# A change to a kernel

A Trainium2 kernel in Tile. Each change is traced through the code before it is run; then its result is given, and at the end why.

## The inputs

From the reference program:

~~~python
D_MODEL = 1024
BATCH = 1
SEQ = 1024
DEPTH = 2
CTX_LEN = 256
GRID_W = 64
HEAD_DIM = 64
D_MIX = D_MODEL
D_LRU = D_MIX // 2
LRU_BLOCKS = D_LRU // HEAD_DIM
LRU_BLOCK = D_LRU // LRU_BLOCKS
LRU_CONV_W = 4
LRU_PAD = (2, 1)
LRU_C = 8.0
GA_HEADS = D_MIX // 4 // HEAD_DIM
GA_KV = GA_HEADS // 2
WA_HEADS = D_MIX // 4 // HEAD_DIM
WA_KV = WA_HEADS // 2
WINDOW = 128
Q_BLOCK = 128
D_FF = 2816
FFN_CONV_W = 3
FFN_PAD = (1, 1)
ROPE_BASE = 10000.0
EPS = 1e-6
NEG_INF = -1e30
ATTN_SCALE = HEAD_DIM ** -0.5
IN_SPLITS = (D_LRU, D_LRU, GA_HEADS * HEAD_DIM, GA_KV * HEAD_DIM, GA_KV * HEAD_DIM,
             WA_HEADS * HEAD_DIM, WA_KV * HEAD_DIM, WA_KV * HEAD_DIM)
D_IN = sum(IN_SPLITS)
kernel_name = "hymba_style_rglru_gqa_swa_convffn_dit"
_drawn_inputs = setup_inputs
def setup_inputs(seed: int = 0) -> dict:
    key = jax.random.key(seed)
    ks = jax.random.split(key, 26)
    f32 = jnp.float32
    def nrm(k, shape, s):
        return jax.random.normal(k, shape, f32) * s
    u = jax.random.uniform(ks[12], (DEPTH, 2, D_LRU), f32, 0.9, 0.999)
    a0 = u ** (1.0 / LRU_C)
    lam = jnp.log(a0) - jnp.log1p(-a0)
    return {
        "x": nrm(ks[0], (BATCH, SEQ, D_MODEL), 1.0),
        "c": nrm(ks[1], (BATCH, D_MODEL), 1.0),
        "ctx": nrm(ks[2], (BATCH, CTX_LEN, D_MODEL), 1.0),
        "c_ctx": nrm(ks[3], (D_MODEL,), 1.0),
        "w_mod": nrm(ks[4], (DEPTH, D_MODEL, 6 * D_MODEL), 0.5 * D_MODEL ** -0.5),
        "b_mod": nrm(ks[5], (DEPTH, 6 * D_MODEL), 0.02),
        "norm1_g": 1.0 + nrm(ks[6], (DEPTH, D_MODEL), 0.05),
        "w_in": nrm(ks[7], (DEPTH, D_MODEL, D_IN), D_MODEL ** -0.5),
        "lru_conv_w": nrm(ks[8], (DEPTH, LRU_CONV_W, D_LRU), LRU_CONV_W ** -0.5),
        "lru_conv_b": nrm(ks[9], (DEPTH, D_LRU), 0.01),
        "lru_w_a": nrm(ks[10], (DEPTH, 2, LRU_BLOCKS, LRU_BLOCK, LRU_BLOCK), LRU_BLOCK ** -0.5),
        "lru_b_a": nrm(ks[11], (DEPTH, 2, D_LRU), 0.01),
        "lru_w_x": nrm(ks[13], (DEPTH, 2, LRU_BLOCKS, LRU_BLOCK, LRU_BLOCK), LRU_BLOCK ** -0.5),
        "lru_b_x": nrm(ks[14], (DEPTH, 2, D_LRU), 0.01),
        "lru_lam": lam,
        "ga_q_norm_g": 1.0 + nrm(ks[15], (DEPTH, HEAD_DIM), 0.05),
        "ga_k_norm_g": 1.0 + nrm(ks[16], (DEPTH, HEAD_DIM), 0.05),
        "wa_sink": nrm(ks[17], (DEPTH, WA_HEADS), 0.5),
        "w_out": nrm(ks[18], (DEPTH, D_MIX, D_MODEL), D_MIX ** -0.5),
        "norm2_g": 1.0 + nrm(ks[19], (DEPTH, D_MODEL), 0.05),
        "w_up": nrm(ks[20], (DEPTH, D_MODEL, 2 * D_FF), D_MODEL ** -0.5),
        "ffn_conv_w": nrm(ks[21], (DEPTH, FFN_CONV_W, 2 * D_FF), FFN_CONV_W ** -0.5),
        "ffn_conv_b": nrm(ks[22], (DEPTH, 2 * D_FF), 0.01),
        "w_down": nrm(ks[23], (DEPTH, D_FF, D_MODEL), D_FF ** -0.5),
        "final_norm_g": 1.0 + nrm(ks[24], (D_MODEL,), 0.05),
    }
def setup_inputs(seed=0):
    import zlib
    import numpy as np
    out = dict(_drawn_inputs(seed))
    spreads = {}
    factors = {'lru_b_a': 45.345,
     'lru_b_x': 24.375,
     'ga_q_norm_g': 8.0,
     'ga_k_norm_g': 8.0,
     'wa_sink': 64.0,
     'norm2_g': 3.007,
     'ffn_conv_b': 8.0}
    for name, (base, spread) in spreads.items():
        noise = np.random.default_rng([zlib.crc32(name.encode()), seed]).standard_normal(out[name].shape)
        drawn = base * np.exp(spread * noise) if base else spread * noise
        out[name] = jnp.asarray(drawn.astype(out[name].dtype))
    for name, factor in factors.items():
        out[name] = (out[name] * factor).astype(out[name].dtype)
    return out
~~~

## The kernel

This version passes the check below. Parts that the changes do not touch are left out, as marked.

~~~python
import math
from contextlib import ExitStack
import numpy as np
import concourse.bass as bass
import concourse.tile as tile
from concourse import mybir
F32 = mybir.dt.float32
F32R = mybir.dt.float32r
BF16 = mybir.dt.bfloat16
AF = mybir.ActivationFunctionType
OP = mybir.AluOpType
AX = mybir.AxisListType
P = 128
D = 1024
KT = D // P
SEQ = 1024
CTX = 256
TOK = SEQ + CTX
DEPTH = 2
HD = 64
DFF = 2816
NH = DFF // P
EPS = 1e-6
CHUNKS = {"c": (0, CTX), "A": (CTX, 512), "B": (CTX + 512, 512), "B0": (CTX + 512, 256), "B1": (CTX + 768, 256)}
PAD = 1288
PC, PL = 2, 260
NROW = 116
O_N1, O_N2, O_CW, O_CB, O_BA, O_BX, O_LAM, O_BM, O_FG = 0, 8, 16, 32, 36, 44, 52, 60, 108
SB0 = 16640
SB_END = 229368
class Region:
    def __init__(self, b, base, size):
        self.b, self.base, self.size, self.at = b, base, size, 0
    def take(self, name, shape, dtype=F32):
        t = self.b.sb(name, shape, dtype, self.base + self.at)
        n = int(np.prod(shape[1:])) * (2 if dtype == BF16 else 4)
# ... lines 37 to 42 stand in the diff
        self.n = 0
        self.ps_i = {}
    def sb(self, name, shape, dtype, off):
        self.n += 1
        return self.nc.alloc_sbuf_tensor_at(f"{name}_{self.n}", list(shape), dtype, offset=off).ap()
    def bank(self, ring):
        i = self.ps_i.get(ring, 0)
        self.ps_i[ring] = i + 1
        return self.banks[ring[i % len(ring)]]
    def act(self, out, in_, func=AF.Copy, **kw):
        return self.nc.scalar.activation(out, in_, func, **kw)
    def mm(self, out, lhsT, rhs, start, stop):
        return self.nc.tensor.matmul(out, lhsT, rhs, start=start, stop=stop)
    def tr(self, out, in_, n=P):
        return self.nc.tensor.transpose(out, in_, self.ident[:n, :n])
    def stt(self, out, in0, scalar, in1, op0, op1, eng=None):
        return (eng or self.nc.vector).scalar_tensor_tensor(out, in0, scalar, in1, op0=op0, op1=op1)
    def split(self, hi, lo, src, pool_lo=False):
        self.act(hi, src)
        if pool_lo:
            self.nc.gpsimd.tensor_tensor(lo, src, hi.bitcast(F32), op=OP.subtract)
        else:
            self.nc.vector.tensor_sub(lo, src, hi.bitcast(F32))
    def gemm(self, out, terms):
        n = len(terms) * 3
        i = 0
        for (wh, wl), (xh, xl) in terms:
            for a, b in ((wh, xh), (wh, xl), (wl, xh)):
                self.mm(out, a, b, i == 0, i == n - 1)
                i += 1
    def layout(self):
        at = SB0
        def reg(size):
            nonlocal at
            r = Region(self, at, size)
            at += size
# ... lines 79 to 90 stand in the diff
        if off is None:
            off = self.W0 + (self.w_i % 6) * 4096
            self.w_i += 1
        return self.sb("w", [P, 1024], F32R, off)
    def rawslot(self):
        t = self.sb("raw", [P, 1024], F32, self.R0 + (self.r_i % 2) * 4096)
        self.r_i += 1
        return t
    def weight(self, src, kk, n, offs=(None, None), pool_lo=True):
        raw = self.rawslot()
        self.nc.sync.dma_start(raw.rearrange("p (k n) -> p k n", k=kk), src)
        hi, lo = self.wslot(offs[0]), self.wslot(offs[1])
        self.split(hi, lo, raw, pool_lo=pool_lo)
        return hi.rearrange("p (k n) -> p k n", k=kk), lo.rearrange("p (k n) -> p k n", k=kk)
    def xtile(self, k, ch):
        if ch == "c":
            t = self.sb("ac", [P, 2, CTX], F32R, self.A0 + (32 + k) * 2048)
            return t[:, 0], t[:, 1]
        i = (0 if ch == "A" else 16) + 2 * k
        return tuple(self.sb("a", [P, 512], F32R, self.A0 + (i + j) * 2048) for j in range(2))
    def xlo(self, k, ch):
        if ch == "c":
            return self.A0 + (32 + k) * 2048 + 1024
        return self.A0 + ((0 if ch == "A" else 16) + 2 * k + 1) * 2048
    def new_x(self, chunks):
        return {ch: [self.xtile(k, ch) for k in range(KT)] for ch in chunks}
    def constants(self):
        nc, io, rc = self.nc, self.io, self.rc
        cst = self.sb("cst", [P, 516 + 128], F32, self.X0)
        nc.sync.dma_start(cst, io["cst"])
        self.ident = rc.take("ident", [P, P])
        nc.vector.tensor_copy(self.ident, cst[:, 0:128])
        self.identb = rc.take("identb", [P, P], BF16)
        nc.vector.tensor_copy(self.identb, cst[:, 0:128])
        self.masks = rc.take("masks", [P, 4, P], BF16)
        nc.vector.tensor_copy(self.masks.rearrange("p a b -> p (a b)"), cst[:, 128:640])
        self.bm = rc.take("bm", [P, 4])
        nc.vector.tensor_copy(self.bm, cst[:, 640:644])
        self.ones = rc.take("ones", [P, 1])
        nc.vector.memset(self.ones, 1.0)
        self.ones32 = rc.take("ones32", [P, 32])
        nc.vector.memset(self.ones32, 1.0)
        self.epsc = rc.take("epsc", [P, 1])
        nc.vector.memset(self.epsc, EPS)
        self.rope_at = rc.base + rc.at
        rc.take("rope", [P, 8, 2, HD])
        self.pcol = [rc.take("pcol", [P, NROW]) for _ in range(DEPTH)]
        self.fcol = [rc.take("fcol", [P, 4, 44]) for _ in range(DEPTH)]
        self.mod = [rc.take("mod", [P, 6, 2, KT]) for _ in range(DEPTH)]
        self.gs = [rc.take("gs", [P, 2, 2, KT]) for _ in range(DEPTH)]
        self.cond = rc.take("cond", [P, KT, 32])
        self.lcol = rc.take("lcol", [P, DEPTH, 4, 8])
        self.qkg = [rc.take("qkg", [P, 2, HD]) for _ in range(DEPTH)]
        self.sink = [rc.take("sink", [P, 4]) for _ in range(DEPTH)]
        self.small = [rc.take("small", [P, 60]) for _ in range(4)]
        self.mt = [rc.take("mt", [P, 32]) for _ in range(3)]
    def load_x(self, ch):
        nc, io = self.nc, self.io
        c0, n = CHUNKS[ch]
# ... lines 150 to 165 left out
    def htiles(self):
        return [self.sb("h", [P, TOK], F32, self.H0 + k * 5120) for k in range(KT)]
# ... lines 168 to 171 left out
    def params_early(self):
        nc, io = self.nc, self.io
# ... lines 174 to 176 left out
        ps = self.bank((6,))
# ... lines 178 to 180 left out
    def params_load(self, l, o):
        nc, io = self.nc, self.io
        ra = self.sb("ra", [NROW, P], F32, o)
        rows = [(io["norm1_g"][l], O_N1, 8), (io["norm2_g"][l], O_N2, 8),
# ... lines 185 to 203 left out
        ps = self.bank((4,))
        self.tr(ps[:, :NROW], ra, NROW)
        self.act(self.pcol[l], ps[:, :NROW])
        ps = self.bank((5,))
# ... lines 208 to 235 left out
    def mod_step(self, l, step, raw=None):
        nc = self.nc
        j, k = divmod(step, KT)
        if raw is None:
            raw = self.rawslot()
# ... lines 241 to 251 left out
        ps = self.bank((6,))
# ... lines 253 to 264 left out
    def mod_rows(self, l, js, width, bufs):
        nc = self.nc
        pc = self.pcol[l]
        todo, raws = [], {}
        for j in js:
            cs = range(2 if j < 2 or l < DEPTH - 1 else 1)
            w = width // len(cs)
            todo += [(j, cs, w, c0, k) for c0 in range(0, D, w) for k in range(KT)]
        def load(i):
            if i >= len(todo):
                return
            j, cs, w, c0, k = todo[i]
            raws[i] = self.sb("mraw", [P, w], F32, bufs[i % len(bufs)])
            nc.sync.dma_start(raws[i], self.io["w_mod"][l][k * P:(k + 1) * P, j * D + c0:j * D + c0 + w])
        for i in range(len(bufs)):
            load(i)
        for i, (j, cs, w, c0, k) in enumerate(todo):
            yield
            raw = raws.pop(i)
            if k == 0:
                acc = [self.sb("macc", [P, w], F32, self.rope_at + 4 * w * c) for c in cs]
            for c in cs:
                col = self.cond[:, k, c:c + 1]
                if k == 0:
                    nc.vector.tensor_scalar(acc[c], raw, col, None, op0=OP.mult)
                else:
                    self.stt(acc[c], raw, col, acc[c], OP.mult, OP.add)
            load(i + len(bufs))
            if k < KT - 1:
                continue
            yield
            yield
            ng = w // P
            ps = self.bank((7,))
            for c in cs:
                for g in range(4):
                    o = (g % ng) * P
                    nc.tensor.matmul(ps[32 * g:32 * g + 32, c * P:(c + 1) * P], self.ones32,
                                     acc[c][:, o:o + P], start=True, stop=True, tile_position=(0, 32 * g))
            s = self.sb("ms", [P, 256], F32, self.rope_at)[:, :P * len(cs)]
            nc.vector.tensor_copy(s, ps[:, :P * len(cs)])
            yield
            ps = self.bank((7,))
            n0 = c0 // P
            for c in cs:
                self.tr(ps[:, c * P:(c + 1) * P], s[:, c * P:(c + 1) * P])
            for c in cs:
                v = ps[:, c * P:(c + 1) * P].rearrange("p (g r) -> p r g", g=4)[:, 0, :ng]
                m = self.mod[l][:, j, c, n0:n0 + ng]
                nc.vector.tensor_tensor(m, v, pc[:, O_BM + 8 * j + n0:O_BM + 8 * j + n0 + ng], op=OP.add)
                if j in (1, 4):
                    q = (O_N1 if j == 1 else O_N2) + n0
                    self.stt(self.gs[l][:, j // 4, c, n0:n0 + ng], m, 1.0, pc[:, q:q + ng], OP.add, OP.mult)
    def mod_fill(self):
        for s in (*range(16, 32), *range(40, 48)):
            self.mod_step(0, s, self.sb("mraw", [P, 1024], F32, self.X0 + 35872) if s < 32 else None)
            yield
    def rstd_from(self, out, v, t):
# ... lines 323 to 325 left out
        nc.vector.tensor_tensor(t, out, out, op=OP.mult)
        nc.vector.tensor_tensor(t, t, v, op=OP.mult)
        nc.vector.tensor_scalar(t, t, -0.5, 1.5, op0=OP.mult, op1=OP.add)
        nc.vector.tensor_tensor(out, out, t, op=OP.mult)
    def stats_add(self, ch, k):
        nc = self.nc
        c0, n = CHUNKS[ch]
        src = self.h[k][:, c0:c0 + n]
        if k < 2:
            acc = self.sb("acc", [P, n], F32, self.T0 + 2048 * k)
# ... lines 336 to 342 stand in the diff
            else:
                nc.vector.tensor_add(self.acc[0], self.acc[0], sq)
            if k == 6:
                nc.vector.tensor_add(self.acc[0], self.acc[0], self.acc[1])
    def stats_fin(self, ch):
        nc = self.nc
        n = CHUNKS[ch][1]
        nb = n // P
        ps = self.bank((6,))
        for b in range(nb):
            self.mm(ps[:, b:b + 1], self.acc[0][:, b * P:(b + 1) * P], self.ones, True, True)
        s = self.small[{"A": 0, "B": 1, "c": 2, "B0": 1, "B1": 2}[ch]]
        v, y, t = s[:, 0:nb], s[:, 8:8 + nb], s[:, 16:16 + nb]
# ... lines 356 to 368 stand in the diff
            self.stt(t, self.h[k][:, c0:c0 + n], self.gs[l][:, w, c, k:k + 1], bc[:, :n], OP.mult, OP.mult)
            hi, lo = x[k]
            if k in (2, 5):
                self.act(t, t, AF.Identity, bias=sh)
                self.act(hi, t)
                nc.gpsimd.tensor_tensor(lo, t, hi.bitcast(F32), op=OP.subtract)
                continue
            self.act(hi, t, AF.Identity, bias=sh)
            self.stt(lo, t, sh, hi.bitcast(F32), OP.add, OP.subtract)
    def stats(self, ch):
        for k in range(KT):
            self.stats_add(ch, k)
        return self.stats_fin(ch)
    def norm(self, l, w, ch, x):
        self.norm_apply(l, w, ch, x, self.stats(ch))
    def load_bd(self, l):
# ... lines 385 to 387 left out
        for a, name in ((0, "lru_w_a"), (1, "lru_w_x")):
            for o in range(2):
                for d in range(2):
                    src = self.io[name][l, d].rearrange("(t o) c e -> o c t e", o=2)[o]
                    nc.sync.dma_start(bd[64 * o:64 * o + 64, a, d, :, 64 * o:64 * o + 64], src)
        self.bd = bd
    def proj(self, l, i, ch, x, w, ring):
        n = CHUNKS[ch][1]
        ps = self.bank(ring)
        self.gemm(ps[:, :n], [((w[0][:, k], w[1][:, k]), x[ch][k]) for k in range(KT)])
        return i, ch, ps[:, :n]
    def lru_evac(self, l, i, ch, ps):
        ct, gate = divmod(i, 2)
        c0, n = CHUNKS[ch]
        if not gate:
            r = self.lru_raw(ct)
            p0 = PC if ch == "c" else PL + c0 - CTX
            self.act(r[:, p0:p0 + n], ps)
        else:
            self.act(self.lru_gate(ct)[:, c0:c0 + n], ps, AF.Gelu_apprx_tanh)
    def lslot(self, i, w=TOK):
        return self.sb("lru", [P, w], F32, self.X0 + i * 5120 + (32 if i else 0))
    def lru_raw(self, ct):
        if ct not in self.raws:
            r = self.raws[ct] = self.lslot(0, PAD)
            for a, b in ((0, 2), (258, 260), (1284, 1286)):
                self.nc.gpsimd.memset(r[:, a:b], 0.0)
        return self.raws[ct]
# ... lines 416 to 419 left out
    def lru_conv(self, l, ct):
        pc = self.pcol[l]
        r = self.raws[ct]
        u = self.lslot(1)
        cw = lambda i: pc[:, O_CW + 4 * i + ct:O_CW + 4 * i + ct + 1]
        for p0, c0, n in ((PC, 0, CTX), (PL, CTX, SEQ)):
            self.act(u[:, c0:c0 + n], r[:, p0:p0 + n], AF.Identity, bias=pc[:, O_CB + ct:O_CB + ct + 1],
                     scale=cw(2))
# ... lines 428 to 430 left out
    def lru(self, l, ct, u):
# ... lines 432 to 434 left out
        for d in range(2):
            j = 4 * d + ct
            A, B, C = (self.lslot(3 + (self.lru_i + q) % 4) for q in range(3))
# ... lines 438 to 462 left out
        c0 = 0 if l < DEPTH - 1 else CTX
# ... lines 464 to 468 left out
    def lru_weight(self, l, i, pool_lo=True):
# ... lines 470 to 474 left out
    def in_proj(self, l, x, wc, fillers):
        nc, io = self.nc, self.io
        need = l < DEPTH - 1
        win = io["w_in"][l].rearrange("(k p) n -> p k n", p=P)
        self.raws, self.gates, self.ya, self.lru_i = {}, {}, {}, 0
# ... lines 480 to 486 left out
        def load(grp):
            ex = {1: (self.X0, self.X0 + 35872), 3: (self.X0 + 10240, self.X0 + 14336)}
            wp[grp] = [self.weight(win[:, 4 * q:4 * q + 4, 1024 + 256 * grp:1280 + 256 * grp], 4, 256,
                                   ex[grp] if q and grp in ex else (None, None), pool_lo=grp != 1)
                       for q in range(2)]
        done = set()
        for ct in range(4):
            for i in (2 * ct, 2 * ct + 1):
# ... lines 495 to 498 left out
                for ch in ("A", "B", "c"):
                    if ch == "c" and i % 2 and not need:
                        continue
                    for i2 in ((0, 1, 2) if (i, ch) == (0, "A") else (i,)):
                        if (i2, ch) not in done:
                            done.add((i2, ch))
                            ps = self.proj(l, i2, ch, x, wc[i2], (i2,) if (i, ch) == (0, "A") else (3, 0, 1, 2))
                            if (ct, i2) == (0, 2):
                                late = ps
# ... lines 508 to 524 left out
        self.gk, self.gv = hs(6, [P, 10, P]), hs(7, [P, 10, P])
        for grp in range(4):
# ... lines 527 to 530 left out
            for tt in range(10):
# ... lines 532 to 537 left out
                for k in range(KT):
                    ah, al = (z[:, o:o + P] for z in x[ch][k])
                    wh, wl = (z[:, k % 4] for z in wp[grp][k // 4])
# ... lines 541 to 558 left out
        for _ in fillers:
            pass
    def rms_heads(self, l):
# ... lines 562 to 568 left out
        for i, (x, nh, o, n) in enumerate(sets):
            m = n * nh
            sq = self.sb("sq", [P, 512], F32, self.RT + 2048 * (i % self.RN))
# ... lines 572 to 590 left out
    def apply_rope(self, xs, nh):
        nc = self.nc
        i = 0
        for x, t, n in xs:
# ... lines 595 to 598 left out
            bc = lambda z, w: z.unsqueeze(2).to_broadcast([P, n, nh, w])
# ... lines 600 to 630 left out
        return self.sb("t2", [P, 512], dtype, self.TT + 2048 * (self.t2_i % 2))
    def prologue(self, l, kind, g, q, ctxq, unit):
# ... lines 633 to 641 left out
        for b in range(2):
            tt = b if ctxq else 2 + 2 * q + b
# ... lines 644 to 647 left out
        ps = self.bank((6, 7))
# ... lines 649 to 657 left out
        mt = self.mt[i]
        nkb = 1 if ctxq else 3 if not win else 2
        for h in range(2):
            for b in range(2):
# ... lines 662 to 666 left out
                else:
                    j = 2 * q + b
                    lo, hi = max(j - 1, 0), min(j + 1, 7)
# ... lines 670 to 696 left out
        ps = self.bank((6, 7))
# ... lines 698 to 702 left out
    def main(self, l, kind, g, q, ctxq, unit, mix, tick):
# ... lines 704 to 719 left out
        late = []
# ... lines 721 to 754 left out
        for _ in self.pend:
            pass
        self.pend = self.finish(kind, g, q, ctxq, O, late, mix)
    def finish(self, kind, g, q, ctxq, O, late, mix):
# ... lines 759 to 773 left out
        ch, o = ("c", 0) if ctxq else ("A", q * 256) if q < 2 else ("B", (q - 2) * 256)
        hi, lo = mix[ch][k]
# ... lines 776 to 790 left out
        self.units = []
# ... lines 792 to 802 left out
    def prep_all(self, l):
        for un in self.units:
# ... lines 805 to 809 left out
            unit = {"kv": self.kvs[idx]}
# ... lines 811 to 814 left out
    def attention(self, l, mix):
        units = self.units
        self.RT, self.RN = self.A0 + 30 * 2048, 2
        side = iter(())
        steps = 9
        def tick(left):
            i = self.cur
            next(side, None)
            if self.ready >= min(i + 3, len(units)):
                return
            need = (i + 2 - self.ready) * steps - self.done
            if i + 2 < len(units) and units[i + 1][:2] != units[i][:2]:
                need += 4
            for _ in range(max(2, -(-need // (left + 1)))):
                if self.ready >= min(i + 3, len(units)):
                    return
                r = self.ready
                with self.tc.high_priority(200):
                    next(self.preps, None)
                self.done = 0 if self.ready > r else self.done + 1
        self.done = 0
        for i, un in enumerate(units):
            self.cur = i
            while self.ready <= i:
                next(self.preps)
                self.done = 0
            self.main(l, *un, self.state[i], mix, tick)
            if i < 4:
                self.mix_lru(l, i, mix)
            if i == 4:
                side = self.load_window(l)
            if i == len(units) // 2 - 3:
                for _ in side:
                    pass
        for _ in self.pend:
            pass
    def mix_lru(self, l, ct, mix):
        for ch in mix:
            c0, n = CHUNKS[ch]
            hi, lo = mix[ch][ct]
            self.split(hi, lo, self.ya[ct][:, c0:c0 + n])
    def load_window(self, l):
# ... lines 857 to 864 left out
        nc.sync.dma_start(self.wq[0][:, q0:], self.wsp[0, q0:5].rearrange("t p n -> p t n"))
        nc.sync.dma_start(self.wq[1], self.wsp[0, 5:].rearrange("t p n -> p t n"))
        yield
        for w in ((self.wk[:, 2:6], 2, 4), (self.wk[:, 6:10], 6, 4)):
            self.apply_rope([w], 2)
            yield
        for t, n in ((2, 2), (4, 1), (5, 2), (7, 2), (9, 1)):
            self.apply_rope([(self.wq[t // 5][:, t % 5:t % 5 + n], t, n)], 4)
            yield
    def out_proj(self, l, mix, chunks):
# ... lines 875 to 880 stand in the diff
        def one(n, ch, w):
            c0, m = CHUNKS[ch]
            ps = self.bank((0, 1, 2, 3))[:, :m]
# ... lines 884 to 894 stand in the diff
                next(rows, None)
# ... lines 896 to 1003 stand in the diff
        t0 = c0 // P - 2
        fg = self.pcol[0]
        hg = []
        for k in range(KT):
            self.stats_add(ch, k)
            t = self.sb("hg", [P, 512], F32, self.A0 + 2048 * (k + (0 if ch == "A" else 8)) + (1024 if ch == "B1" else 0))
            t = t[:, :n]
            self.act(t, self.h[k][:, c0:c0 + n], AF.Copy, scale=fg[:, O_FG + k:O_FG + k + 1])
            hg.append(t)
        out = [self.sb("ot", [P, D], F32, self.A0 + 2048 * (16 + 2 * (t0 + b))) for b in range(n // P)]
        for half in range(2):
            for b in range(n // P):
                ps = self.bank((4, 5, 7))
                for q in range(4):
                    self.tr(ps[:, q * P:(q + 1) * P], hg[4 * half + q][:, b * P:(b + 1) * P])
                self.act(out[b][:, half * 512:half * 512 + 512], ps)
        y = self.stats_fin(ch)
        for b in range(n // P):
            o = out[b]
            nc.vector.tensor_scalar(o, o, y[:, b:b + 1], None, op0=OP.mult)
            r0 = c0 - CTX + b * P
            nc.sync.dma_start(self.io["out"][0, r0:r0 + P, :], o)
    def build(self, ctx):
        tc, nc, io = self.tc, self.nc, self.io
        pp = ctx.enter_context(tc.tile_pool(name="ps", bufs=1, space=bass.MemoryType.PSUM))
# ... lines 1029 to 1041 stand in the diff
        for k in range(KT):
            self.stats_add("A", k)
        loads = self.params_load(0, self.X0 + 4608)
        for s in range(16):
            next(loads, None)
            next(loads, None)
            if s == 7:
                for _ in loads:
                    pass
            self.mod_step(0, s, self.sb("mraw", [P, 1024], F32, self.X0 + 8704 + 4096 * (s % 5)))
            if s == 8:
                y = self.stats_fin("A")
            if s == 7:
                self.lru_cols(0)
        first = self.first_weights(0)
        x = self.new_x(("A", "B", "c"))
        self.norm_apply(0, 0, "A", x["A"], y)
        self.load_x("B")
        self.norm(0, 0, "B", x["B"])
        self.load_x("c")
        self.norm(0, 0, "c", x["c"])
        self.load_rope()
        for l in range(DEPTH):
            need = l < DEPTH - 1
            chunks = ("A", "B", "c") if need else ("A", "B")
            if l:
                first = self.first_weights(l)
# ... lines 1069 to 1079 stand in the diff
                self.load_rope()
            else:
                last(lambda ch: self.final(ch))
def host_constants():
    cst = np.zeros((P, 644), np.float32)
    cst[:, :128] = np.eye(P, dtype=np.float32)
    r, c = np.meshgrid(np.arange(P), np.arange(P), indexing="ij")
    neg = np.float32(-1e30)
    cst[:, 128:256] = np.where(c > r, neg, np.float32(0))
    cst[:, 256:512] = neg
# ... lines 1090 to 1093 left out
    t = np.arange(SEQ)
# ... lines 1095 to 1099 left out
_INS = ["x", "c", "ctx", "c_ctx", "w_mod", "b_mod", "norm1_g", "w_in", "lru_conv_w", "lru_conv_b", "lru_w_a",
        "lru_b_a", "lru_w_x", "lru_b_x", "lru_lam", "ga_q_norm_g", "ga_k_norm_g", "wa_sink", "w_out", "norm2_g",
        "w_up", "ffn_conv_w", "ffn_conv_b", "w_down", "final_norm_g"]
def kernel(**inputs):
# ... lines 1104 to 1106 left out
    arrays, io = {}, {}
    for name, a in [(n, inputs[n]) for n in _INS] + list(host_constants().items()):
        a = np.ascontiguousarray(a)
        arrays[f"in_{name}"] = a
        io[name] = nc.dram_tensor(f"in_{name}", a.shape, mybir.dt.from_np(a.dtype), kind="ExternalInput").ap()
    io["out"] = nc.dram_tensor("out_0", (1, SEQ, D), F32, kind="ExternalOutput").ap()
    with tile.TileContext(nc) as tc, ExitStack() as ctx:
        Builder(tc, io).build(ctx)
    r = run_bass_kernel_spmd(nc, [arrays], core_ids=[0])
    return r.results[0]["out_0"]
~~~

## The check

Each version is built for the chip and then run in the instruction-level simulator with its race detector on. The run must end, and the outputs must be finite and agree with the reference within bounds. A version can fail by a data race, a semaphore race, a deadlock, NaN or inf, wrong values, a read of memory that it has not written, or a refusal by the build. The simulator fills memory that was never written with NaN and refuses most reads of bytes that still belong to an earlier tile. Tile gives a tile its slot at its first write; tiles of one tag take their slots in the order in which the code first writes them, while other ready work may be reordered; a deadlock over slots is found when the kernel is built.

## Change 1, to the kernel above

~~~diff
--- before.py
+++ after.py
@@ -37,6 +37,208 @@
         self.at += (n + 31) // 32 * 32
         assert self.at <= self.size, (name, self.at, self.size)
         return t
+class UpProj:
+    RING = (0, 1, 2, 3, 4, 5, 6)
+    def __init__(self, b, l, chunks):
+        self.b, self.l = b, l
+        self.cs = "c" in chunks
+        S = lambda i: b.A0 + 16384 * i
+        two = lambda i: [(S(i) + 4096 * k, S(i) + 4096 * k + 2048) for k in range(4)]
+        at = {"11": two(0), "21": two(1), "t3": two(2), "t2": two(3), "22": two(7),
+              "t1": [(S(6) + 2048 * k, S(5) + 2048 * k) for k in range(4)],
+              "t4": [(S(6) + 8192 + 2048 * k, S(5) + 8192 + 2048 * k) for k in range(4)]}
+        self.x = {n: [tuple(b.sb("x" + n, [P, 512], F32R, o) for o in os) for os in v] for n, v in at.items()}
+        self.f = {n: [b.sb("x" + n, [P, 512], F32, os[1]) for os in v] for n, v in at.items()}
+        self.xc = [b.xtile(k, "c") for k in range(KT)]
+        self.units = [b.W0 + 4096 * (i - 4) for i in range(10)]
+        if not self.cs:
+            self.units += [S(4) + 4096 * i for i in range(4)]
+        self.u = 4
+        self.w = {}
+        self.late = []
+        self.wup = b.io["w_up"][l].rearrange("(k p) n -> p k n", p=P)
+        b.ps_i.pop(self.RING, None)
+        o = S(8)
+        self.fr = [b.sb("fr", [P, PAD], F32, o + 5152 * j) for j in range(2)]
+        self.cv = [b.sb("cv", [P, PAD], F32, o + 5152 * (2 + j)) for j in range(2)]
+        self.p1 = [b.sb("p1", [P, 512], F32, o + 5152 * 4 + 2048 * j) for j in range(2)]
+    def norm(self, ch):
+        b, nc, l = self.b, self.b.nc, self.l
+        ahead = self.ahead() if ch == "B" else iter(())
+        for k in range(KT):
+            b.stats_add(ch, k)
+        next(ahead, None)
+        y = b.stats_fin(ch)
+        next(ahead, None)
+        if ch == "c":
+            return b.norm_apply(l, 1, ch, self.xc, y)
+        c0, n = CHUNKS[ch]
+        bc = b.rstd_rows(ch, y)
+        for _ in ahead:
+            pass
+        sh = lambda k: b.mod[l][:, 3, 0, k:k + 1]
+        def scaled(t, k):
+            b.stt(t, b.h[k][:, c0:c0 + n], b.gs[l][:, 1, 0, k:k + 1], bc, OP.mult, OP.mult)
+        def both(name, k, t, s):
+            hi, lo = self.x[name][k]
+            b.act(hi, t, AF.Identity, bias=s)
+            b.stt(lo, t, s, hi.bitcast(F32), OP.add, OP.subtract)
+        f = self.f
+        if ch == "A":
+            for k in range(KT):
+                t = f["t1"][k] if k < 4 else f["t4"][k - 4]
+                scaled(t, k)
+                both("11" if k < 4 else "21", k % 4, t, sh(k))
+            return
+        d = b.mt[2][:, 16:20]
+        nc.vector.tensor_tensor(d, b.mod[l][:, 3, 0, 4:8], b.mod[l][:, 3, 0, 0:4], op=OP.subtract)
+        for k in range(4):
+            t1, t2, t3, t4, x2 = (f[q][k] for q in ("t1", "t2", "t3", "t4", "22"))
+            scaled(t3, k)
+            nc.vector.tensor_tensor(t1, t3, t1, op=OP.subtract)
+            scaled(x2, k + 4)
+            b.stt(t2, x2, sh(k + 4), t1, OP.add, OP.subtract)
+            b.stt(t3, x2, d[:, k:k + 1], t3, OP.add, OP.subtract)
+            b.stt(t4, t4, sh(k + 4), t2, OP.add, OP.subtract)
+            both("22", k, x2, sh(k + 4))
+            for t in ("t2", "t3", "t4", "t1"):
+                hi, lo = self.x[t][k]
+                b.split(hi, lo, f[t][k], pool_lo=t in ("t1", "t4"))
+    def unit(self):
+        o = self.units[self.u % len(self.units)]
+        self.u += 1
+        return o
+    def load(self, j, z, k0, k1, o):
+        t = z * NH + j
+        raw = self.b.sb("wr", [P, k1 - k0, P], F32, o)
+        self.b.nc.sync.dma_start(raw, self.wup[:, k0:k1, t * P:(t + 1) * P])
+        return raw
+    def pair(self, k, o, oh):
+        return [self.b.sb("w", [P, k, P], F32R, q) for q in (oh, o)]
+    def plain(self, j, z):
+        k0 = 0 if z == 0 or self.cs else 4
+        o = self.unit()
+        oh = self.unit() if k0 == 0 else o + 2048
+        raw = self.load(j, z, k0, 8, o)
+        hi, lo = self.pair(8 - k0, o, oh)
+        self.b.split(hi, lo, raw, pool_lo=True)
+        for k in range(k0 // 4, 2):
+            q = 4 * k - k0
+            self.w[j, "gv"[z] + str(k + 1)] = hi[:, q:q + 4], lo[:, q:q + 4]
+    def sums_g(self, j):
+        o = self.unit()
+        self.sg = self.load(j, 0, 0, 8, o), o, self.unit()
+    def sums_v(self, j):
+        b, nc = self.b, self.b.nc
+        o = self.unit()
+        v, oh = self.load(j, 1, 0, 8, o), self.unit()
+        g, og, ogh = self.sg
+        tt = lambda e, out, x, y, op: e.tensor_tensor(out, x, y, op=op)
+        tt(nc.vector, v[:, 4:], v[:, :4], v[:, 4:], OP.add)
+        tt(nc.gpsimd, v[:, :4], g[:, :4], v[:, :4], OP.subtract)
+        tt(nc.vector, g[:, :4], v[:, 4:], g[:, :4], OP.subtract)
+        tt(nc.gpsimd, g[:, 4:], g[:, 4:], g[:, :4], OP.subtract)
+        for raw, r, h, names in ((g, og, ogh, ("s2", "s4")), (v, o, oh, ("s3", "s1"))):
+            hi, lo = self.pair(8, r, h)
+            b.split(hi, lo, raw, pool_lo=True)
+            for q, n in enumerate(names):
+                self.w[j, n] = hi[:, 4 * q:4 * q + 4], lo[:, 4 * q:4 * q + 4]
+    def mm(self, j, w, x):
+        ps = self.b.bank(self.RING)
+        wh, wl = self.w[j, w]
+        self.b.gemm(ps, [((wh[:, k], wl[:, k]), self.x[x][k]) for k in range(4)])
+        return ps
+    def context(self, j, z):
+        if not self.cs:
+            return lambda: None
+        ps = self.b.bank(self.RING)[:, :256]
+        self.b.gemm(ps, [((wh[:, k], wl[:, k]), self.xc[4 * q + k])
+                         for q in range(2) for wh, wl in (self.w[j, "gv"[z] + str(q + 1)],) for k in range(4)])
+        return lambda: self.b.act(self.fr[z][:, PC:PC + 256], ps)
+    WHAT = {1: ("g1", "11"), 2: ("g2", "21"), 6: ("s2", "t2"), 3: ("s4", "22"), 7: ("s3", "t3"), 4: ("v2", "t4"),
+            5: ("s1", "t1")}
+    def part(self, j, n):
+        b, nc = self.b, self.b.nc
+        w, x = self.WHAT[n]
+        ps = b.bank(self.RING)
+        wh, wl = self.w[j, w]
+        b.gemm(ps, [((wh[:, k], wl[:, k]), self.x[x][k]) for k in range(4)])
+        gA, gB = (self.fr[0][:, PL + 512 * i:PL + 512 * i + 512] for i in range(2))
+        vA, vB = (self.fr[1][:, PL + 512 * i:PL + 512 * i + 512] for i in range(2))
+        u = self.p1[j % 2]
+        def take():
+            add = lambda out, y: nc.vector.tensor_tensor(out, ps, y, op=OP.add)
+            if n == 1:
+                b.act(u, ps)
+            elif n == 5:
+                add(gB, gB)
+                add(vB, vB)
+            else:
+                add(*{2: (gA, u), 6: (u, u), 3: (gB, u), 7: (vB, u), 4: (vA, vB)}[n])
+        return take
+    def ahead(self):
+        for j, n in ((0, 1), (1, 1), (0, 2), (1, 2)):
+            self.late.append(self.context(0, n - 1) if self.cs and j else self.part(j, n))
+            yield
+    def early(self):
+        self.plain(0, 0)
+        self.plain(0, 1)
+        if not self.cs:
+            self.plain(1, 0)
+    def conv(self, j, z):
+        b, fc = self.b, self.b.fcol[self.l]
+        a0, a1 = (PC if self.cs else PL), PL + SEQ
+        t = z * NH + j
+        c, r = self.cv[z], self.fr[z]
+        b.act(c[:, a0:a1], r[:, a0:a1], AF.Identity, scale=fc[:, 1, t:t + 1], bias=fc[:, 3, t:t + 1])
+        b.stt(c[:, a0:a1], r[:, a0 - 1:a1 - 1], fc[:, 0, t:t + 1], c[:, a0:a1], OP.mult, OP.add)
+        b.stt(c[:, a0:a1], r[:, a0 + 1:a1 + 1], fc[:, 2, t:t + 1], c[:, a0:a1], OP.mult, OP.add)
+        if z == 0:
+            return b.act(c[:, a0:a1], c[:, a0:a1], AF.Silu)
+        g = self.cv[0]
+        b.nc.vector.tensor_mul(g[:, a0:a1], g[:, a0:a1], c[:, a0:a1])
+        b.nc.sync.dma_start(b.ysp[j][:, a0 - PC:a1 - PC], g[:, a0:a1])
+    def run(self, fillers):
+        b = self.b
+        for r in self.fr:
+            for p, q in ((0, 2), (258, 260), (1284, 1286)):
+                b.nc.gpsimd.memset(r[:, p:q], 0.0)
+        def fill(n):
+            for _ in range(n):
+                next(fillers, None)
+        for take in self.late:
+            take()
+        for j in range(NH):
+            if j > (0 if self.cs else 1):
+                self.part(j, 1)()
+                self.context(j, 0)()
+                self.part(j, 2)()
+            if j:
+                self.plain(j, 1)
+            if (self.cs or j) and j < NH - 1:
+                self.plain(j + 1, 0)
+            if j == 0:
+                self.sums_g(0)
+                self.sums_v(0)
+            if j < NH - 1:
+                self.sums_g(j + 1)
+            fill(2)
+            self.part(j, 6)()
+            self.part(j, 3)()
+            if 0 < j < NH - 1:
+                self.sums_v(j + 1)
+            fill(2)
+            self.part(j, 7)()
+            self.part(j, 4)()
+            if j == 0:
+                self.sums_v(1)
+            else:
+                self.context(j, 1)()
+            fill(2)
+            self.part(j, 5)()
+            fill(2)
+            self.conv(j, 0)
+            self.conv(j, 1)
 class Builder:
     def __init__(self, tc, io):
         self.tc, self.nc, self.io = tc, tc.nc, io
@@ -79,12 +281,11 @@
             return r
         self.rc = reg(15840)
         self.A0 = at; at += 40 * 2048
+        self.X0 = at; at += 8 * 5152
+        self.R0 = at; at += 2 * 4096
         self.H0 = at; at += 8 * 5120
         self.W0 = at; at += 6 * 4096
-        self.R0 = at; at += 2 * 4096
-        self.X0 = at
-        self.XS = SB_END - at
-        assert self.XS >= 8 * 5152, self.XS
+        assert at <= SB_END, at
         self.w_i = 0
         self.r_i = 0
     def wslot(self, off=None):
@@ -336,7 +537,7 @@
             self.act(acc, src, AF.Square)
             self.acc = [acc] if k == 0 else self.acc + [acc]
         else:
-            sq = self.sb("sq", [P, n], F32, self.T0 + 2048 * (2 + k % 3))
+            sq = self.sb("sq", [P, n], F32, self.T0 + 2048 * (2 + k % self.TN))
             self.act(sq, src, AF.Square)
             if k in (3, 5):
                 nc.gpsimd.tensor_tensor(self.acc[1], self.acc[1], sq, op=OP.add)
@@ -356,13 +557,17 @@
         nc.vector.tensor_scalar(v, ps[:, :nb], 1.0 / D, EPS, op0=OP.mult, op1=OP.add)
         self.rstd_from(y, v, t)
         return y
-    def norm_apply(self, l, w, ch, x, y):
-        nc = self.nc
-        c0, n = CHUNKS[ch]
-        c = 1 if ch == "c" else 0
+    def rstd_rows(self, ch, y):
+        n = CHUNKS[ch][1]
         bc = self.bank((4, 5))
         for b in range(n // P):
             self.tr(bc[:, b * P:(b + 1) * P], y[:, b:b + 1].to_broadcast([P, P]))
+        return bc
+    def norm_apply(self, l, w, ch, x, y):
+        nc = self.nc
+        c0, n = CHUNKS[ch]
+        c = 1 if ch == "c" else 0
+        bc = self.rstd_rows(ch, y)
         for k in range(KT):
             t = self.sb("nt", [P, n], F32, self.xlo(k, ch))
             sh = self.mod[l][:, 3 * w, c, k:k + 1]
@@ -875,6 +1080,7 @@
         nc, io = self.nc, self.io
         wout = io["w_out"][l].rearrange("(k p) n -> p k n", p=P)
         c0 = 0 if "c" in chunks else CTX
+        chunks = [ch for ch in ("c", "A", "B") if ch in chunks]
         self.h = self.htiles()
         for k in range(KT):
             nc.sync.dma_start(self.h[k][:, c0:], self.hsp[k][:, c0:])
@@ -884,11 +1090,13 @@
             self.gemm(ps, [((w[0][:, k], w[1][:, k]), mix[ch][k]) for k in range(KT)])
             hv = self.h[n][:, c0:c0 + m]
             self.stt(hv, ps, self.mod[l][:, 2, 1 if ch == "c" else 0, n:n + 1], hv, OP.mult, OP.add)
+        def spill(n):
+            nc.sync.dma_start(self.hsp[n][:, c0:], self.h[n][:, c0:])
         rows = iter(())
         for n in range(5):
             w = self.weight(wout[:, :, n * P:(n + 1) * P], 8, P, pool_lo=n > 1)
             if n == 0 and l == 0:
-                rows = self.mod_rows(l, (4,), 1024, [self.MS0] + [self.X0 + 24576 + 2048 * q for q in range(3)])
+                rows = self.mod_rows(l, (4,), 1024, [self.MS0] + [self.X0 + 2048 * q for q in range(3)])
             for ch in chunks:
                 one(n, ch, w)
                 next(rows, None)
@@ -896,108 +1104,89 @@
         for _ in rows:
             pass
         ws = [self.weight(wout[:, :, n * P:(n + 1) * P], 8, P,
-                          tuple(self.X0 + 4096 * (2 * (n - 5) + j) for j in range(2))) for n in range(5, 8)]
-        x = self.new_x(chunks)
+                          tuple(self.X0 + 16384 + 4096 * (2 * (n - 5) + j) for j in range(2))) for n in range(5, 8)]
+        for n in range(5):
+            spill(n)
+        up = UpProj(self, l, chunks)
+        self.T0, self.TN = self.X0 + 40960, 2
         for ch in chunks:
             for n in range(5, 8):
                 one(n, ch, ws[n - 5])
-            self.norm(l, 1, ch, x[ch])
-        return x
-    def ffn(self, l, x, chunks, fillers):
+            if ch == "A":
+                up.early()
+            up.norm(ch)
+        for n in range(5, 8):
+            spill(n)
+        self.T0, self.TN = self.X0 + 30944, 3
+        return up
+    def down_proj(self, l, chunks):
         nc, io = self.nc, self.io
         cs = "c" in chunks
-        wup = io["w_up"][l].rearrange("(k p) n -> p k n", p=P)
-        wdn = io["w_down"][l]
-        fc = self.fcol[l]
-        X = self.X0
-        raws = [self.sb("fr", [P, PAD], F32, X + (4 + j) * 5152) for j in range(2)]
-        for r in raws:
-            for a, b in ((0, 2), (258, 260), (1284, 1286)):
-                nc.gpsimd.memset(r[:, a:b], 0.0)
-        a0 = PC if cs else PL
-        a1 = PL + SEQ
-        order = ("A", "B", "c") if cs else ("A", "B")
-        ys, cv = {}, {}
-        def fetch(j, z):
-            if z < 2:
-                t = z * NH + j
-                return self.weight(wup[:, :, t * P:(t + 1) * P], 8, P)
-            raw = self.rawslot()
-            nc.sync.dma_start(raw, wdn[j * P:(j + 1) * P, :])
-            hi, lo = self.wslot(), self.wslot()
-            self.split(hi, lo, raw, pool_lo=True)
-            return hi, lo
-        stages = [(j, z) for j in range(NH) for z in (0, 1)]
-        for j in range(NH - 3):
-            stages.insert(3 * j + 4, (j, 2))
-        stages += [(j, 2) for j in range(NH - 3, NH)]
-        got = {}
-        def weights(j, z):
-            i = stages.index((j, z))
-            for s in stages[i:i + 2]:
-                if s not in got:
-                    got[s] = fetch(*s)
-            return got[j, z]
-        def up(j, z):
-            wh, wl = weights(j, z)
-            for ch in order:
-                c0, n = CHUNKS[ch]
-                ps = self.bank((0, 1, 2, 3))[:, :n]
-                self.gemm(ps, [((wh[:, k], wl[:, k]), x[ch][k]) for k in range(KT)])
-                p0 = PC if ch == "c" else PL + c0 - CTX
-                self.act(raws[z][:, p0:p0 + n], ps)
-        def conv(j, z):
-            t = z * NH + j
-            c = self.sb("cv", [P, PAD], F32, X + (6 + z) * 5152)
-            r = raws[z]
-            self.act(c[:, a0:a1], r[:, a0:a1], AF.Identity, scale=fc[:, 1, t:t + 1], bias=fc[:, 3, t:t + 1])
-            self.stt(c[:, a0:a1], r[:, a0 - 1:a1 - 1], fc[:, 0, t:t + 1], c[:, a0:a1], OP.mult, OP.add)
-            self.stt(c[:, a0:a1], r[:, a0 + 1:a1 + 1], fc[:, 2, t:t + 1], c[:, a0:a1], OP.mult, OP.add)
-            cv[j, z] = c[:, a0:a1]
-            if z == 0:
-                self.act(cv[j, 0], cv[j, 0], AF.Silu)
-                return
-            g = cv[j, 0]
-            nc.vector.tensor_mul(g, g, cv[j, 1])
-            yo = X + 2 * (j % 2) * 5152 if j < NH - 1 else self.A0 + 32 * 2048
-            yh, yl = (self.sb("y", [P, PAD], F32R, yo + q * 5152) for q in range(2))
-            self.split(yh[:, a0:a1], yl[:, a0:a1], g)
-            ys[j] = (yh, yl)
-        def add(ps, n, ch):
-            c0, m = CHUNKS[ch]
-            hv = self.h[n][:, c0:c0 + m]
-            self.stt(hv, ps, self.mod[l][:, 5, 1 if ch == "c" else 0, n:n + 1], hv, OP.mult, OP.add)
+        a0, a1 = (PC if cs else PL), PL + SEQ
+        A, X = self.A0, self.X0
+        wspots = (A + 49152, A + 57344, X + 20608, X + 28800, X + 36992, self.W0)
+        ys, ws = {}, {}
+        def fetch(j):
+            o = X + 10304 * (j - 20) if j >= 20 else A + 10304 * (j % 4)
+            yh, yl = (self.sb("y", [P, PAD], F32R, o + 5152 * q) for q in range(2))
+            raw = self.sb("yr", [P, PAD], F32, o + 5152)
+            nc.sync.dma_start(raw[:, a0:a1], self.ysp[j][:, a0 - PC:a1 - PC])
+            o = A + 65536 + 8192 * (j - 20) if j >= 20 else wspots[j % 6]
+            wh, wl = (self.sb("w", [P, D], F32R, o + 4096 * q) for q in range(2))
+            wr = self.sb("wr", [P, D], F32, o + 4096)
+            nc.sync.dma_start(wr, io["w_down"][l][j * P:(j + 1) * P, :])
+            self.split(wh, wl, wr, pool_lo=True)
+            self.split(yh[:, a0:a1], yl[:, a0:a1], raw[:, a0:a1])
+            ys[j], ws[j] = (yh, yl), (wh, wl)
         def term(j, n, ch):
             c0, m = CHUNKS[ch]
             p0 = PC if ch == "c" else PL + c0 - CTX
-            hi, lo = got[j, 2]
-            yh, yl = ys[j]
-            return (hi[:, n * P:(n + 1) * P], lo[:, n * P:(n + 1) * P]), (yh[:, p0:p0 + m], yl[:, p0:p0 + m])
-        def down(js, parts, ring, after=None):
-            for j in js:
-                weights(j, 2)
+            (wh, wl), (yh, yl) = ws[j], ys[j]
+            return (wh[:, n * P:(n + 1) * P], wl[:, n * P:(n + 1) * P]), (yh[:, p0:p0 + m], yl[:, p0:p0 + m])
+        def acc(n, ch):
+            if ch == "c":
+                o = X + 16384 + 1024 * n if n < 4 else A + 41216 + 1024 * (n - 4)
+            else:
+                o = (A + 65536 if ch == "A" else X) + 2048 * n
+            return self.sb("da", [P, CHUNKS[ch][1]], F32, o)
+        def group(js, parts, ring, evac):
             for ch in parts:
+                c0, m = CHUNKS[ch]
+                g = self.mod[l][:, 5, 1 if ch == "c" else 0]
                 for n in range(KT):
-                    ps = self.bank(ring[ch] if after else ring)[:, :CHUNKS[ch][1]]
+                    ps = self.bank(ring[ch] if isinstance(ring, dict) else ring)[:, :m]
                     self.gemm(ps, [term(j, n, ch) for j in js])
-                    add(ps, n, ch)
-                    if n in (1, 4, 7):
-                        next(fillers, None)
-                if after is not None:
-                    after(ch)
-        for j in range(NH):
-            up(j, 0)
-            conv(j, 0)
-            up(j, 1)
-            if j == NH - 1:
-                conv(j, 1)
-            if 0 < j < NH - 2:
-                down((j - 1,), order, (4, 5, 6))
-            if j < NH - 1:
-                conv(j, 1)
-        down((NH - 3,), order, (0, 1, 2, 3, 4, 5))
-        ring = {ch: (3, 7) if ch == "c" else (0, 1, 2, 3, 7) for ch in CHUNKS}
-        return lambda after: down((NH - 2, NH - 1), order if cs else ("A", "B0", "B1"), ring, after)
+                    evac(n, ch, ps, g[:, n:n + 1], self.h[n][:, c0:c0 + m])
+                yield ch
+        def first(n, ch, ps, g, hv):
+            self.act(acc(n, ch), ps, AF.Copy, scale=g)
+        def add(n, ch, ps, g, hv):
+            self.stt(hv, ps, g, hv, OP.mult, OP.add)
+        order = ("A", "B", "c") if cs else ("A", "B")
+        fetch(0)
+        fetch(1)
+        self.h = self.htiles()
+        for q in range(0, NH - 2, 2):
+            fetch(q + 2)
+            fetch(q + 3)
+            if q == 0:
+                for ch in order:
+                    c0, m = CHUNKS[ch]
+                    for k in range(KT):
+                        nc.sync.dma_start(self.h[k][:, c0:c0 + m], self.hsp[k][:, c0:c0 + m])
+            for ch in group((q, q + 1), order, (0, 1, 2, 3, 4, 5, 6), first if q == 0 else add):
+                if q:
+                    continue
+                c0, m = CHUNKS[ch]
+                for n in range(KT):
+                    hv = self.h[n][:, c0:c0 + m]
+                    eng = nc.vector if ch == "A" else nc.gpsimd
+                    eng.tensor_tensor(hv, hv, acc(n, ch), op=OP.add)
+        def last(after):
+            ring = {ch: (3, 7) if ch == "c" else (0, 1, 2, 3, 7) for ch in CHUNKS}
+            for ch in group((NH - 2, NH - 1), order if cs else ("A", "B0", "B1"), ring, add):
+                after(ch)
+        return last
     def final(self, ch):
         nc = self.nc
         c0, n = CHUNKS[ch]
@@ -1029,13 +1218,14 @@
         self.banks = [pp.tile([P, 512], F32, name=f"bank{i}", tag=f"bank{i}") for i in range(8)]
         self.hsp = nc.dram_tensor("h_spill", [KT, P, TOK], F32).ap()
         self.wsp = nc.dram_tensor("w_spill", [2, 10, P, 256], F32).ap()
+        self.ysp = nc.dram_tensor("y_spill", [NH, P, PL + SEQ - PC], F32).ap()
         self.layout()
         self.constants()
         self.mr = [self.rc.take("mr", [P, 4, 2], F32R) for _ in range(3)]
         self.MS0 = self.rc.base + self.rc.at
         self.rc.at += 2048
         assert self.rc.at <= self.rc.size, self.rc.at
-        self.T0 = self.X0 + 30944
+        self.T0, self.TN = self.X0 + 30944, 3
         self.params_early()
         self.h = self.htiles()
         self.load_x("A")
@@ -1069,11 +1259,12 @@
             self.in_proj(l, x, first, self.mod_fill() if l == 0 else iter(()))
             mix = self.new_x(chunks)
             self.attention(l, mix)
-            x = self.out_proj(l, mix, chunks)
+            up = self.out_proj(l, mix, chunks)
             fill = self.mod_rows(l + 1, range(6), 512, (self.MS0, self.rope_at + 2048)) if need else iter(())
-            last = self.ffn(l, x, chunks, fill)
+            up.run(fill)
             for _ in fill:
                 pass
+            last = self.down_proj(l, chunks)
             if need:
                 x = self.new_x(("A", "B", "c"))
                 last(lambda ch: self.norm(l + 1, 0, ch, x[ch]))
~~~

### Trace

1. Hunks, in order.
- `UpProj`: new Strassen-style up projection. Operand tiles sit in `S(i) = A0 + 16384*i`, weight units at `W0 + 4096*(i-4)`, `fr`, `cv`, `p1` at `S(8)`, PSUM ring 0–6.
- `layout`: order becomes A0, X0, R0, H0, W0.
- `stats_add`: `k % self.TN`.
- `rstd_rows` is split out of `norm_apply`; banks (4,5).
- `out_proj`: chunk order c, A, B; moved `mod_rows` buffers and `ws`; `spill` to `hsp`; `T0 = X0+40960`, `TN = 2`.
- `down_proj` replaces `ffn`: reloads `ysp` and `h`, tiles `da`.
- `build`: DRAM `y_spill`, new calls.

2. Layout in bytes. A0 = 16640+15840 = 32480. X0 = 114400, R0 = 155616, H0 = 163808, W0 = 204768, end 229344 ≤ 229368. With `T0 = X0+40960` = 155360 and `TN = 2`, four 2048 slots end at 163552, inside R0 and below H0. `ws` spans X0+16384 to X0+40960 and stops at T0.

3. Regions relative to A0. X0 = A0+81920 = S(5). S(5) and S(6) cover X0 to X0+32768; S(7) reaches X0+49152; `S(8)` = A0+131072 lies 256 bytes below H0 (A0+131328). `fr`, `cv`, `p1` take 4·5152+4096 = 24704, ending at A0+155776. Unit 0 is W0−16384 = A0+155904, so they do not meet. These bytes are `h`'s; they are first written in `run`, after the `spill` reads. `early` starts at `self.u = 4`, which is W0 itself.

4. Do the norm tiles hit live data? Order is c, A, B.
- Norm c writes `xc` at slots 32–39, after the three `one(n,"c")` calls have read mix c.
- Norm A writes "11" and "21" in S(0), S(1) (mix A, consumed), and `f["t1"]`, `f["t4"]` at `os[1]`, in S(5) = X0 to X0+16384, below `ws`.
- Norm B writes t3, t2 in S(2), S(3) (mix B, consumed), the hi halves in S(6) over `ws` (consumed by `one(n,"B")`), and "22" in S(7). The "22" tiles k=2,3 overlap T0, but `rstd_rows` follows `stats_fin`, which last read `acc`.

5. `both("11", k, t, s)` writes lo at S(0), not over `t`, so `f["t1"][k]` keeps the unshifted x1A and `f["t4"]` the unshifted x2A for chunk B. `both("22")` writes lo in place over `x2`, after t2 and t3 have read it, as `self.x` and `self.f` alias the same offset.

6. Algebra. Capital X is shifted. a11=g1, a12=g2, a21=v1, a22=v2; b11=X1A, b12=X1B, b21=X2A, b22=X2B.
- t1 = x1B−x1A = b12−b11.
- t2 = X2B−t1 = b22−T1.
- t3 = x2B+(sh2−sh1)−x1B = b22−b12.
- t4 = X2A−t2 = −T4 of Winograd.
- `sums_v`: v[4:] = v1+v2 = S1; v[:4] = g1−v1 = S3; g[:4] = S1−g1 = S2; g[4:] = g2−S2 = S4. The names ("s2","s4") and ("s3","s1") match the halves.
- Takes: u=P1; gA=P2+P1; u=P1+P6; gB=P3+u; vB=P7+u; vA=P4'+vB, with P4' = −a22·T4; then P5 is added to gB and vB.
This gives C12=U2+P3+P5, C21=U3−P4, C22=U3+P5. vA reads vB before P5 lands, as required.

7. PSUM banks in `norm("B")`. `b.ps_i.pop(self.RING)` restarts the ring at 0. `ahead` takes banks 0, 1, 2, 3; `stats_fin` uses 6 and `bc` 4 or 5. The ring (0,1,2,3) of `one` is finished before `ahead` starts. The takes run at the start of `run`, before ring index 4 is used, and banks 0–3 are reused later. `mod_rows` fillers use bank 7, outside the ring. Each `add` has a single PSUM input and runs on VectorE; `gpsimd` operands are all SBUF.

8. `ahead` with cs: (0,1) part g1; (1,1) `context(0,0)`; (0,2) part g2; (1,2) `context(0,1)`, which needs v1, v2 from `plain(0,1)` with k0=0. That explains the skipped context at j=0. Without cs: parts for j=0,1 using `p1[0]`, `p1[1]`. Takes in order: u0; u1; gA = P2(0)+u0; then (1,2) writes gA = P2(1)+u1.

9. Is that last take safe? `part` sets `gA = self.fr[0][:, PL:PL+512]` whatever j is; only `u = self.p1[j % 2]` is doubled. `for take in self.late: take()` issues all four before the j loop. So with `cs` false (l=1, chunks A,B), the take of (1,2) overwrites gA of j=0 with j=1's value before `conv(0,0)` reads `fr[0]`. Both writes are VectorE writes to one tensor, ordered by Tile, so this is not a race. In the loop, `if j > (0 if self.cs else 1)` skips parts 1 and 2 for j=0 and j=1. At j=0 nothing rewrites gA: takes 6, 3, 7, 4, 5 write u, gB, vB, vA. `conv(0,0)` therefore uses the gate pre-activation of hidden tile 1 for the 512 tokens of chunk A. At j=1 gA still holds j=1's value, since `conv` writes `cv`, so j=1 is right.

10. Size of the error. Hidden tile 0, 128 of 2816 channels, gets a foreign gate on tokens 0–511 in the last layer. That replaces 1/22 of the FFN terms, a relative error near sqrt(2/22) ≈ 0.3 of the FFN output on half the tokens. With `norm2_g` scaled by 3 the FFN term is large in `h`. The values stay finite.

11. Weight units, cs, 10 units. early: g(0) 4,5; v(0) 6,7. j=0: g(1) 8,9; `sums_g(0)` 0,1; `sums_v(0)` 2,3; `sums_g(1)` 4,5 (g(0) consumed in `ahead`); after part 4, `sums_v(1)` 6,7, with v2(0) just read. j=1: parts 1, 2 and context read 8,9; v(1) takes 8,9; g(2) 0,1 (s2, s4 of j=0 done); `sums_g(2)` 2,3; `sums_v(2)` after part 3 takes 4,5 (s2, s4 of j=1 done). j=2: v(2) 6,7 (s3, s1 of j=1 done); g(3) 8,9; `sums_g(3)` 0,1; `sums_v(3)` 2,3.

12. Step 11 needs a correction check on `sums_v(2)`: it works on g in 2,3 and v in 4,5, and `sums_v(3)` takes 2,3 after part (2,3) has read s4 there. The pattern holds with 8 units per trip. Without cs, 14 units at 7 per trip; early uses 4,5 / 6 / 7,8, all in W0, and j=0 takes 9–13, 0, then 1,2, none live.

13. `down_proj`. `ysp` columns a0−PC to a1−PC are written and read alike; width 1282. y slots j%4 end at A+41216; at q the fetches q+2, q+3 replace q−2, q−1. `wspots` X+36992+8192 ends at X+45184, inside R0, which is idle here. `da` for A at A+65536 and B at X are used at q=0 only; the j≥20 tiles there come at q=18. c accumulators end at X+20480 and A+45312, clear of `wspots`. `last` norms write x["A"], x["B"] in A0–A+65536 while terms 20, 21 sit at A+65536.. and X..X+20608; c runs last, so x["c"] overwrites w20 and w21 after use. T0 = X0+30944 is clear of them. `h` is reloaded from `hsp` after the spills.

14. Some of the lines of `in_proj`, attention and `first_weights` that address X0, W0, R0 are left out; the printed offsets, X0+35872+4096 and `lslot(6)` ending at 35872, fit in 41216.

15. Weighing. No space, bank or ordering fault shows in the printed lines. The overwrite of gA in step 9 happens on every schedule in layer 1 and gives finite but wrong output on tokens 0–511 and their conv neighbour. The run should end and fail the comparison.

Verdict before the run: it gives wrong values (chance of passing: 6 in 100).

### Result

The version read memory that it had not written, or went out of bounds.

~~~text
RuntimeError: Attempt to read data for sbuf tensor da_1565_11666 (id: 1570) accessed memory that's potentially conflicting with
  - da_1557_11632 (line 249, 
~~~

## Trying a fix

The message says that `da_1565` (id 1570) was read on bytes belonging to `da_1557`; its list is cut. `acc(n, ch)` in `down_proj` calls `self.sb` each time, so `first` writes eight `da` tensors, 1557 to 1564, and the addition opens `da_1565` for n = 0 at `da_1557`'s offset. It was never written. The change's `acc` caused this in every chunk; no other printed tile is reopened so. The read must name the written tensor; a dictionary inside `acc` supplies it for all chunks. Separately, step 9 is right: without context, hidden tile 1's late take (1, 2) overwrites `gA` before `conv(0, 0)`. Holding it until j = 1 keeps bank 3 until part 3 there needs it, and precedes part 6's change of `u`.

~~~diff
--- before.py
+++ after.py
@@ -207,7 +207,10 @@
             for _ in range(n):
                 next(fillers, None)
+        held = None if self.cs else self.late.pop()
         for take in self.late:
             take()
         for j in range(NH):
+            if j == 1 and held is not None:
+                held()
             if j > (0 if self.cs else 1):
                 self.part(j, 1)()
@@ -1126,5 +1129,5 @@
         A, X = self.A0, self.X0
         wspots = (A + 49152, A + 57344, X + 20608, X + 28800, X + 36992, self.W0)
-        ys, ws = {}, {}
+        ys, ws, das = {}, {}, {}
         def fetch(j):
             o = X + 10304 * (j - 20) if j >= 20 else A + 10304 * (j % 4)
@@ -1145,9 +1148,12 @@
             return (wh[:, n * P:(n + 1) * P], wl[:, n * P:(n + 1) * P]), (yh[:, p0:p0 + m], yl[:, p0:p0 + m])
         def acc(n, ch):
+            if (n, ch) in das:
+                return das[n, ch]
             if ch == "c":
                 o = X + 16384 + 1024 * n if n < 4 else A + 41216 + 1024 * (n - 4)
             else:
                 o = (A + 65536 if ch == "A" else X) + 2048 * n
-            return self.sb("da", [P, CHUNKS[ch][1]], F32, o)
+            das[n, ch] = self.sb("da", [P, CHUNKS[ch][1]], F32, o)
+            return das[n, ch]
         def group(js, parts, ring, evac):
             for ch in parts:
~~~

Each addition now reads the tensor that `first` wrote, and `gA` holds tile 0 until its convolution. No bytes are added. At j = 0 the five parts use banks 4, 5, 6, 0 and 1; at j = 1 parts 6 and 3 use 2 and 3, so the held sum in bank 3 is read in time. The remaining risk is an overlap with left-out lines, or a further fault in code behind the stopped read, such as the last group's tiles. Chance of passing: 77 in 100.

The patched version passed the check.

The run confirms the patched version as a whole in the simulator; it was not run on a chip. The cached `da` tile puts writer and reader under one name at the offset already used, and the held take keeps tile 0's `gA` for its convolution, a cure of wrong values. The two cures were not run apart, so the pass alone does not prove the need for the held take. Nothing of the change is given up; bank 3 is only held longer.

## Why change 1 failed

By the check, most reads of bytes that still belong to an earlier tile are refused; ownership goes by the tile written, not by offset. Before the change, `add` put PSUM straight into `h`, with no `da`.

For `gA`, one buffer holds one hidden tile until its last reader. Formerly `up(j, 0)` came directly before `conv(j, 0)`.

Both `da` names have one offset, so on a chip the bytes likely hold the intended values if the ScalarE write is ordered before the read. With the cached tile the read follows a write of the same tile, which Tile orders.

The trace in hindsight. Step 13 missed the fault, though its sentence on `da` is true as written: "`da` for A at A+65536 and B at X are used at q=0 only". It checked offsets and lifetimes and took it that `acc(n, ch)` gives the writer and the reader the same tile. Asking who writes `da` under the name that is read would have shown otherwise.

Step 15's "The run should end and fail the comparison" is false as a result: the run stopped at a refused read. Its "No space, bank or ordering fault shows in the printed lines" also misleads, since `acc` and both of its call sites are printed in the diff.

The `gA` overwrite of step 9 is a real second fault by reading; its effect on the output was not run. It lies in layer 1, after layer 0's `down_proj`, so it is met later. The patched version does not have it.

Step 3 is slightly off: the first 256 bytes from `S(8)` belong to R0, not to `h`.

To carry over. Where a helper allocates a named SBUF tensor at a fixed offset on every call, list its call sites and check that each read uses the same object that was written. An equal offset does not satisfy the simulator's ownership check.
